# A change to a kernel

A Trainium2 kernel in raw Bass for eight cores. Each change is traced through the code before it is run; then its result is given, and at the end why.

## The inputs

From the reference program:

~~~python
D_MODEL = 1024
BATCH = 16
SEQ = 256
DEPTH = 4
DEC_BATCH = 4
DEC_SEQ = 2048
PAST_LEN = 512
GRID_W = 64
N_MIXERS = 2
N_CONV_LAYERS = (DEPTH + 1) // 2
N_NA_LAYERS = DEPTH // 2
CONV_WIDTH = D_MODEL
CONV_K = 31
N_HEADS = 16
HEAD_DIM = D_MODEL // N_HEADS
NA_WIDTH = N_HEADS * HEAD_DIM
NA_ROW_WIN = 8
NA_COL_WIN = 16
Q_BLOCK = 128
EPS = 1e-6
NEG_INF = -1e30
def setup_inputs(seed: int = 0) -> dict:
    key = jax.random.key(seed)
    ks = jax.random.split(key, 20)
    f32 = jnp.float32
    nrm = lambda k, shape, s: jax.random.normal(k, shape, f32) * s
    return {
        'x_prompt': nrm(ks[0], (BATCH, SEQ, D_MODEL), 1.0),
        'x_sample': nrm(ks[1], (DEC_BATCH, DEC_SEQ, D_MODEL), 1.0),
        'c': nrm(ks[2], (DEC_BATCH, D_MODEL), 1.0),
        'cache_k': nrm(ks[3], (DEC_BATCH, N_NA_LAYERS, PAST_LEN, N_HEADS, HEAD_DIM), 1.0),
        'cache_v': nrm(ks[4], (DEC_BATCH, N_NA_LAYERS, PAST_LEN, N_HEADS, HEAD_DIM), 1.0),
        'c_ctx': nrm(ks[5], (D_MODEL,), 1.0),
        'norm_g': 1.0 + nrm(ks[6], (DEPTH, D_MODEL), 0.02),
        'ada_w': nrm(ks[7], (DEPTH, D_MODEL, 3 * D_MODEL), 0.5 * D_MODEL ** -0.5),
        'ada_b': nrm(ks[8], (DEPTH, 3 * D_MODEL), 0.02),
        'conv_w_in': nrm(ks[9], (N_CONV_LAYERS, D_MODEL, 3 * CONV_WIDTH), D_MODEL ** -0.5),
        'conv_dw_w': nrm(ks[10], (N_CONV_LAYERS, CONV_K, CONV_WIDTH), CONV_K ** -0.5),
        'conv_dw_b': nrm(ks[11], (N_CONV_LAYERS, CONV_WIDTH), 0.02),
        'conv_ln_g': 1.0 + nrm(ks[12], (N_CONV_LAYERS, CONV_WIDTH), 0.02),
        'conv_ln_b': nrm(ks[13], (N_CONV_LAYERS, CONV_WIDTH), 0.02),
        'conv_w_out': nrm(ks[14], (N_CONV_LAYERS, CONV_WIDTH, D_MODEL), CONV_WIDTH ** -0.5),
        'na_w_in': nrm(ks[15], (N_NA_LAYERS, D_MODEL, 4 * NA_WIDTH), D_MODEL ** -0.5),
        'na_rpb': nrm(ks[16], (N_NA_LAYERS, N_HEADS, 2 * NA_ROW_WIN - 1, 2 * NA_COL_WIN - 1), 0.1),
        'na_w_out': nrm(ks[17], (N_NA_LAYERS, NA_WIDTH, D_MODEL), NA_WIDTH ** -0.5),
        'final_g': 1.0 + nrm(ks[18], (D_MODEL,), 0.02),
    }
~~~

## The kernel

This version passes the check below. Parts that the changes do not touch are left out, as marked.

~~~python
import numpy as np
from collections import defaultdict
from contextlib import ExitStack
import concourse.bass as bass
import concourse.mybir as mybir
from concourse.bass_utils import run_bass_kernel_spmd
F32 = mybir.dt.float32
BF16 = mybir.dt.bfloat16
ALU = mybir.AluOpType
AF = mybir.ActivationFunctionType
AX = mybir.AxisListType
NCORES = 8
DEPTH = 4
D = 1024
NCH = 8
GW = 64
TP = 512
SEQ = 256
CK = 31
PAST = 512
NEG = -30000.0
EPS = 1e-6
class Tally:
    def __init__(self, nc, stack, known):
        self.nc, self.stack, self.known = nc, stack, known
        self.sems, self.count, self.at = {}, defaultdict(int), {}
    def sem(self, kind):
        if kind not in self.sems:
            self.sems[kind] = self.stack.enter_context(self.nc.semaphore("s_" + kind))
        return self.sems[kind]
    def mark(self, kind, *event, by=1):
        self.count[kind] += by
        self.at[(kind, *event)] = self.count[kind]
        return self.sem(kind), by
    def need(self, kind, *event):
        return self.sem(kind), self.known[(kind, *event)]
class Once:
    def __init__(self, eng):
        self.eng, self.seen = eng, {}
    def wait_ge(self, sem, value):
        if value > self.seen.get(sem.name, 0):
            self.seen[sem.name] = value
            self.eng.wait_ge(sem, value)
SPAN = [1584, 1568, 1296, 1280, 1024]
T0 = [0, 512, 1024, 1296, 0]
TEND = [512, 1024, 1296, 1584, 512]
LAG = 5
NU4 = 5
def tiles(l):
    return [ti for ti in range(4) if T0[ti] < SPAN[l]] + [4]
def width(l, ti):
    return 512 if ti == 4 else min(TEND[ti], SPAN[l]) - T0[ti]
def units_of(l):
    out = [("p", p, qb) for p in range(2) for qb in range(SEQ // 64)]
    out += [("s", i, cb) for i in range(SPAN[l + 1] // 256) for cb in range(4)]
    if SPAN[l + 1] % 256:
        out.append(("x", SPAN[l + 1] // 256, 0))
    return out
UNITS = {l: units_of(l) for l in (1, 3)}
def local_keys(unit):
    return SEQ if unit[0] == "p" or unit[1] == 0 else 384
def v_quads(l):
    ng = SPAN[l] // 256
    out = [[(w, g) for g in range(4)] for w in (0, 3)]
    out.append([(w, g) for w in (0, 3) for g in range(4, ng)])
    if SPAN[l] % 256:
        out.append([(2, None)])
    out.append([(4, b) for b in range(4)])
    return out
def spread_norm(l, ti):
    return l in (0, DEPTH) or ti == 4
# ... lines 72 to 76 left out
    def ada_load():
        if ada_at["load"] < len(ada_items):
            add(("adaload",) + ada_items[ada_at["load"]][1:])
            ada_at["load"] += 1
# ... lines 81 to 93 left out
    def ada_until(l):
        while ada_at["use"] < len(ada_items) and ada_items[ada_at["use"]][1] <= l:
            ada_step()
    def mods(l, ti):
        return [("mod" if l < DEPTH else "fin", l, ti, c) for c in range(NCH)]
# ... lines 99 to 141 left out
    def stat(l, ti, c):
        out = [("sq", l, ti, c)]
        if c >= 2:
            out.append(("sqm", l, ti, c - 2))
        if c == NCH - 1:
            out += [("sqm", l, ti, c - 1), ("sqm", l, ti, c), ("rstd", l, ti)]
        return out
# ... lines 149 to 201 left out
    def proj(l, n):
        out = []
        for ti in tiles(l)[:-1]:
            out.append(("k", l, n, ti))
            if ti in tiles(l + 1):
                out.append(("q", l, n, ti))
        out += [("v", l, n, i) for i in range(len(v_quads(l)) - 1)]
        out.append(("vwin", l, n))
        return out, [("k", l, n, 4), ("q", l, n, 4), ("v", l, n, len(v_quads(l)) - 1)]
# ... lines 211 to 218 left out
        def whole(item):
            if item[0] in "qkv":
                add(("ph", l, item, 0))
                add(("ph", l, item, 1))
            add(item)
        whole(own[0])
        add(("rspread", l, 4))
        for it in own[1:3]:
# ... lines 227 to 229 left out
        for it in own[3:] + prompt:
# ... lines 231 to 233 left out
        def unit(what, k):
            if 0 <= k < last:
                add((what, l) + every[k])
# ... lines 237 to 292 left out
    def stats(*which):
        return [it for ti in which for c in range(NCH) for it in stat(0, ti, c)]
# ... lines 295 to 299 left out
    before = {k: mods(0, ti) for k, ti in enumerate(tl)}
    before[0] = [("rspread", 0, 0)] + before[0]
# ... lines 302 to 309 left out
        before, behind = {2: left}, {0: [("rspread", l + 1, 4)]}
    order.extend(left)
    return order
def bank_plan(order):
    plan, freed = {}, {}
    ring = defaultdict(int)
    def take(b, *event):
        before = freed.get(b)
        freed[b] = event
        return b, before
    def turn(banks, *event):
        ring[banks] += 1
        return take(banks[ring[banks] % len(banks)], *event)
    for it in order:
        what, l = it[0], it[1]
        key = it[1:]
        if what == "ada":
            plan[it] = [take(7, "mods", *key)]
        elif what == "sqm" and it[3] == 0:
            plan[it] = [take(7, "cmp", l, it[2])]
        elif what == "sqm":
            plan[it] = [(7, None)]
        elif what == "ab":
            plan[it] = [turn((0, 1, 2, 3), "u", *key), turn((0, 1, 2, 3), "u", *key)]
        elif what == "conv":
            plan[it] = [turn((4, 5), "lsq", *key)]
        elif what == "lsum":
            plan[it] = [take(6, "ln_var", l, tiles(l + 1)[-1])] if it[2:] == (0, tiles(l)[0]) else [(6, None)]
        elif what == "z":
            plan[it] = [turn((0, 1, 2), "zgate", *key)]
        elif what == "rspread":
            plan[it] = [take(4 + tiles(0).index(it[2]) % 2 if l == 0 else 6, "scaled", *key, NCH - 1)]
        elif what == "spread":
            plan[it] = [take(b, "lnb_fill", *key) for b in ((3, 4) if it[2] == tiles(l + 1)[0] else (5, 7))]
        elif what == "out":
            plan[it] = [turn((3, 4, 5), "x", *key)]
        elif what in ("q", "k", "v"):
            event = {"q": "qt", "k": "kout" if it[3] == 4 else "kt", "v": "vout" if it[3] == len(v_quads(l)) - 1 else "v"}[what]
            event = (event,) + key
            if what == "v" and v_quads(l)[it[3]][0][0] == 2:
                event = ("vx",) + key[:2]
            plan[it] = [turn((0, 1, 2, 3, 4, 5, 7), *event) if it[2] == 0 else take(7, *event)]
        elif what == "qk":
            b = 2 * ((it[2] * len(UNITS[l]) + it[3]) % 2)
            plan[it] = [take(b, "p", *key), take(b + 1, "p", *key)]
        elif what == "pt":
            plan[it] = [take(4 + (it[2] * len(UNITS[l]) + it[3]) % 2, "ptc", *key)]
        elif what == "pv":
            plan[it] = [take(6, "onorm", *key)]
        elif what == "ot":
            b, before = take(4 + (it[2] * len(UNITS[l]) + it[3]) % 2, "attended", *key)
            plan[it] = [(b, before if before[0] == "attended" else None)]
    return plan
NT = 4
NTR = 2
def slot_plan(order):
    plan, freed, at = {}, {}, 0
    tr_plan, tr_freed, tr_at = {}, {}, 0
    zg_plan, zg_freed, zg_at = {}, {}, 0
    def take(*event):
        nonlocal at
        t, at = at % NT, at + 1
        before = freed.get(t)
        freed[t] = (event[0] + str(t),) + event[1:] if event[0].endswith("_out") else event
        return t, before
    for it in order:
        what, key = it[0], it[1:]
        if what == "mod":
            plan[it] = [take("h", *key)]
        elif what == "fin":
            plan[it] = [take("y_out", *key)]
        elif what == "ab":
            plan[it] = [take("u", *key)]
        elif what == "z" and it[1] % 2 == 0:
            plan[it] = [take("gated", *key)]
            zg_plan[it] = zg_at % 4, zg_freed.get(zg_at % 4)
            zg_freed[zg_at % 4] = ("gated",) + key
            zg_at += 1
        elif what == "z":
            plan[it] = [take("gated", *key)]
        elif what == "k" and it[3] == 4:
            plan[it] = [take("k_out", *key)]
# ... lines 392 to 399 left out
def build_program(known):
    nc = bass.Bass("TRN2", target_bir_lowering=False)
    order = work_order()
    plan = bank_plan(order)
    temps, tr_slot, zg_slot = slot_plan(order)
    def din(name, shape):
        return nc.dram_tensor(name, list(shape), F32, kind="ExternalInput").ap()
    def dout(name, shape):
        return nc.dram_tensor(name, list(shape), F32, kind="ExternalOutput").ap()
# ... lines 409 to 430 left out
    us_d = nc.dram_tensor("us", [2, NCH, 128, 15 + SPAN[0]], BF16, kind="Internal").ap()
    up_d = nc.dram_tensor("up", [2, NCH, 128, 558], BF16, kind="Internal").ap()
    rs_d = nc.dram_tensor("rs", [DEPTH + 1, 5, 512], F32, kind="Internal").ap()
    ms_d = nc.dram_tensor("ms", [2, 5, 1024], F32, kind="Internal").ap()
    with ExitStack() as st:
        T = Tally(nc, st, known)
        mark, need = T.mark, T.need
        place = {"at": 16512}
        def sb(name, shape, dt, at=None):
            n = -(-int(np.prod(shape[1:])) * (4 if dt == F32 else 2) // 32) * 32
            if at is None:
                at, place["at"] = place["at"], place["at"] + n
            assert at + n <= 229368
            return nc.alloc_sbuf_tensor_at(name, list(shape), dt, offset=at)
        XT = {ti: sb("X%d" % ti, [128, NCH, TEND[ti] - T0[ti]], F32) for ti in (0, 1, 2, 4)}
        HS = sb("HS", [128, NCH, SPAN[0]], BF16)
        HP = sb("HP", [128, NCH, TP], BF16)
        g_at = place["at"]
        GT = {ti: sb("G%d" % ti, [128, NCH, min(TEND[ti], SPAN[1]) - T0[ti]], BF16) for ti in (0, 1, 2, 4)}
        IDB = sb("IDB", [128, 128], BF16)
        IDF = sb("IDF", [128, 128], F32)
        HALF = sb("HALF", [128, 32], BF16)
        ONES = sb("ONES", [128, 1], BF16)
        POWS = sb("POWS", [128, 8], F32)
        CV = sb("CV", [128, NCH, 2], F32)
        SCT = sb("SCT", [128, NCH, 2], BF16)
        PV = sb("PVEC", [128, 11, NCH], F32)
        ADAB = sb("ADAB", [128, 4, 24], F32)
        TAPS = sb("TAPS", [128, NCH, 32], F32)
        MODS = sb("MODS", [128, 4, 2, 24], F32)
        AMOD = sb("AMOD", [128, 4, 2, NCH], F32)
        TT = [sb("T%d" % k, [128, 512], F32) for k in range(NT)]
        t_at = place["at"]
        TR = [sb("TR%d" % k, [128, 512], F32) for k in range(NTR)]
        q_at = place["at"]
        SQ = [sb("SQ%d" % k, [128, 512], BF16) for k in range(2)]
        LSQ = [sb("LSQ%d" % k, [128, 512], BF16) for k in range(2)]
        ZG = [sb("ZG%d" % k, [128, 512], BF16) for k in range(2)] + LSQ
        CMP = sb("CMP", [128, 5, 4], F32)
        RST = sb("RST", [128, 4], F32)
        MST = sb("MST", [128, 5, 2, 4], F32)
        ADAW = [sb("ADAW%d" % k, [128, NCH, 256], BF16) for k in range(2)]
        STS = sb("ST", [128, 8, 4], F32)
        ST = [STS[:, k, :] for k in range(8)]
        e_at = place["at"]
        XT[3] = sb("X3", [128, NCH, 288], F32)
        GT[3] = sb("G3", [128, NCH, 272], BF16)
        r_at = place["at"]
        ADA0 = [sb("ADA0_%d" % k, [128, NCH, 256], BF16, (g_at + 4096 * k) if k < 7 else r_at) for k in range(8)]
        WZ = {0: [sb("WZC%d" % k, [128, NCH, 512], BF16, r_at + 8192 * k) for k in range(2)],
              1: [sb("WZN%d" % k, [128, NCH, 512], BF16, r_at + 12416 * k) for k in range(2)]}
        WO = {0: [sb("WOC%d" % k, [128, NCH, 512], BF16, r_at + 16384 + 8192 * k) for k in range(2)],
              1: [sb("WON%d" % k, [128, NCH, 512], BF16, r_at + 21632 + 8192 * k) for k in range(2)]}
        CAB = [sb("CAB%d" % k, [128, NCH, 256], BF16, r_at + 8192 + 4096 * k) for k in range(2)]
        U4 = [sb("U4_%d" % k, [128, 4, 570], BF16, r_at + (16384 + 4576 * k if k < 4 else 43008)) for k in range(NU4)]
        UP = sb("UP", [128, 558], BF16, r_at + 34688)
        US0 = sb("US0", [128, 527], BF16, r_at + 35808)
        US = [sb("US%d" % k, [128, 512], BF16, r_at + 36864 + 1024 * k) for k in range(2)]
        DG = [sb("DG%d" % k, [128, 32, 32], BF16, r_at + 38912 + 2048 * k) for k in range(2)]
        LNB = [sb("LNB%d" % k, [128, 2 * 512], F32, r_at + 32768 + 4096 * k) for k in range(2)]
        NWP = [sb("NWP%d" % k, [128, NCH, 384], BF16, r_at + (41984, 17152)[k]) for k in range(2)]
        QT, KT, VW, QX = [], [], [], []
# ... lines 493 to 497 left out
        QP = sb("QP", [128, 8, 128], BF16, t_at)
        KP = sb("KP", [128, TP], BF16, r_at + 15104)
        VP = sb("VP", [128, 4, 128], BF16, r_at + 16128)
        KC = [sb("KC%d" % k, [128, PAST], BF16, r_at + 33024 + 2048 * k) for k in range(2)]
        VC = [sb("VC%d" % k, [128, 4, 128], BF16, r_at + 33024 + 2048 * k + 1024) for k in range(2)]
        TM = [sb("TM0", [128, 1920], BF16, r_at + 37120), sb("TM1", [128, 1920], BF16, e_at)]
        PB = [sb("P%d" % k, [128, 896], BF16, e_at + 3840 + 1792 * k) for k in range(3)]
        PT = [sb("PT%d" % k, [128, 7, 128], BF16, e_at + 9216 + 1792 * k) for k in range(2)]
        OS = [sb("OS%d" % k, [128, 128], BF16, e_at + 12800 + 256 * k) for k in range(3)]
        assert 12800 + 768 <= r_at - e_at and r_at + 48128 <= 229368
        PS = [st.enter_context(nc.psum_tensor("PS%d" % k, [128, 1024], F32)) for k in range(4)]
        def bank(b, n=512):
            return PS[b // 2][:, (b % 2) * 512:(b % 2) * 512 + n]
        def pt_bank(b):
            return bank(b).bitcast(BF16)
        def hid(ti, c, nt):
            return HP[:, c, :] if ti == 4 else HS[:, c, T0[ti]:T0[ti] + nt]
        def key_tokens(l, ti):
            return {0: (0, 512, 0), 1: (512, 512, 512), 2: (1024, 256, 1024), 3: (1296, 288, 1280)}[ti]
        def by_strip(ap):
            return ap.rearrange("p (g s r c) -> p g r s c", s=8, r=4, c=8)
        def by_row(ap):
            return ap.rearrange("p (g r s c) -> p g r s c", s=8, r=4, c=8)
# ... lines 521 to 536 left out
        def row_pieces(l, ti, nt, dst, src):
            if ti == 4 or l % 2 == 0:
                return [(dst[:, 0:nt], src[:, 0:nt])]
            m = nt // 256 * 256
            out = [(by_row(dst[:, g:g + 256])[:, 0], by_strip(src[:, g:g + 256])[:, 0]) for g in range(0, m, 256)]
            return out + ([(dst[:, m:nt], src[:, m:nt])] if nt > m else [])
        def keys_of(unit):
            kind, i, cb = unit
            v = (0, 1, 1, 2)[cb]
            strip = (0, 1, 3, 4)[cb]
            return (strip, 0, 2, 1152 + 256 * v) if i == 0 else (strip, i - 1, 3, 384 * v)
        def chunks_of(n, unit):
            kind, i, cb = unit
            if kind == "p":
                return [(VP, 2 * i + x) for x in range(2)]
            out = [(VW[n % 2], 24 if g == 6 else 6 * cb + g) for g in range(max(i - 1, 0), i + 2)]
            return out + [(VC[n % 2], x) for x in range(4)]
        def key_count(unit):
            return local_keys(unit) + (0 if unit[0] == "p" else PAST)
        def slot_of(l, n, u):
            return n * len(UNITS[l]) + u
        def unit_at(l, k):
            return divmod(k, len(UNITS[l]))
        sq_order = [it[1:] for it in order if it[0] == "sq"]
# ... lines 561 to 563 left out
        def tile_before(l, ti):
            return tiles(l)[tiles(l).index(ti) - 1]
        def us_prev(l, n, ti):
            if ti == 3:
                return n, 1
            return n - 1, (3 if ti == 1 and 3 in tiles(l) else ti)
        def last_out(l):
            return l, tiles(l + 1)[-1], NCH - 1
        def q_pieces(ti, n, nt):
            out = []
            for lo in (0, 64):
                if ti == 4:
                    out.append((lo, 0, 512, QP[lo:lo + 64, :, lo:lo + 64]))
                    continue
                m, b = nt // 64 * 64, T0[ti] // 64
                out.append((lo, 0, m, QT[n % 2][lo:lo + 64, b:b + m // 64, lo:lo + 64]))
                if nt > m:
                    out.append((lo, m, nt, QX[n % 2][lo:lo + 64, lo:lo + 64].rearrange("p (s r c) -> p s r c", s=2, c=8)[:, :, 0, :]))
            return out
        def tensor_program():
            pe, w = nc.tensor, Once(nc.tensor)
            def open_bank(it, x=0):
                b, emptied = plan[it][x]
                if emptied:
                    w.wait_ge(*need(*emptied))
                return b
            def token_sums(b, at, src, nt, c):
                for j in range(4):
                    ins = pe.matmul(bank(b)[0:nt // 4, at + j:at + j + 1], lhsT=src[:, j:nt:4], rhs=ONES[:],
                                    start=(c == 0 and j == 0), stop=(c == NCH - 1 and j == 3))
                return ins
            def project(b, wt, col, ti, nt, part=range(NCH)):
                for c in part:
                    ins = pe.matmul(bank(b, nt), lhsT=wt[:, c, col:col + 128], rhs=hid(ti, c, nt), start=(c == 0), stop=(c == NCH - 1))
                return ins
            w.wait_ge(*need("consts"))
            for it in order:
# ... lines 601 to 730 left out
                elif what == "qk":
# ... lines 732 to 740 left out
                    else:
# ... lines 742 to 748 left out
                        if kind == "x":
                            for x in range(ng):
                                pe.matmul(bank(b)[:, 128 + 128 * x:256 + 128 * x], lhsT=q_of, rhs=KT[s][:, 256 * (g0 + x):256 * (g0 + x) + 128],
                                          start=False, stop=(x == ng - 1))
                        else:
                            k_of = KT[s][:, 0:1536].rearrange("p (g k) -> p g k", k=256)[:, g0:g0 + ng, 32 * strip:32 * strip + 128]
                            pe.matmul(bank(b)[:, 512 - nk:512], lhsT=q_of, rhs=k_of, start=False, stop=True)
                        ins = pe.matmul(bank(b + 1)[:, :], lhsT=q_of, rhs=KC[s][:, :], start=True, stop=True)
                    ins.then_inc(*mark("s_ps", l, n, u))
                elif what == "pt":
                    _, l, n, u = it
                    k = slot_of(l, n, u)
                    chunks = chunks_of(n, UNITS[l][u])
                    w.wait_ge(*need("p", l, n, u))
                    b = open_bank(it)
                    for x in range(len(chunks)):
                        ins = pe.transpose(pt_bank(b)[:, x * 128:(x + 1) * 128], PB[k % 3][:, x * 128:(x + 1) * 128], IDB[:])
                    ins.then_inc(*mark("pt_ps", l, n, u))
                elif what == "pv":
                    _, l, n, u = it
                    unit = UNITS[l][u]
                    k = slot_of(l, n, u)
                    chunks = chunks_of(n, unit)
                    if unit[0] == "p":
                        w.wait_ge(*need("vp", l, n))
                    else:
                        w.wait_ge(*need("v", l, n, 2))
                        if unit[0] == "x":
                            w.wait_ge(*need("vx", l, n))
                        w.wait_ge(*need("vwin_in%d" % (n % 2), l, n))
                        w.wait_ge(*need("vc_in%d" % (n % 2), l, n))
                    w.wait_ge(*need("ptc", l, n, u))
                    b = open_bank(it)
                    if k >= 1:
                        w.wait_ge(*need("onorm1", l, *unit_at(l, k - 1)))
                    for x, (vt, vb) in enumerate(chunks):
                        ins = pe.matmul(bank(b)[:, 0:128], lhsT=PT[k % 2][:, x, :], rhs=vt[:, vb, :], start=(x == 0), stop=(x == len(chunks) - 1))
                    ins.then_inc(*mark("o_ps", l, n, u))
                elif what == "ot":
                    _, l, n, u = it
                    k = slot_of(l, n, u)
                    w.wait_ge(*need("onorm", l, n, u))
                    w.wait_ge(*need("onorm1", l, n, u))
                    b = open_bank(it)
                    for x in range(2):
                        ins = pe.matmul(bank(b)[:, 448:512], lhsT=OS[k % 3][:], rhs=IDB[:, 64 * x:64 * x + 64], start=(x == 0), stop=(x == 1))
                    ins.then_inc(*mark("ot_ps", l, n, u))
        def scalar_program():
            act, w = nc.scalar, Once(nc.scalar)
            def open_temp(it, x=0):
                t, emptied = temps[it][x]
                if emptied:
                    w.wait_ge(*need(*emptied))
                return TT[t]
            w.wait_ge(*need("aux"))
            act.activation(out=SCT[:], in_=CV[:], func=AF.Silu).then_inc(*mark("sct"))
            squares = 0
            for it in order:
                what, l = it[0], it[1]
                if what == "sq":
                    _, l, ti, c = it
                    nt = width(l, ti)
                    if l == 0:
                        w.wait_ge(*need("x_in%d" % ti))
                    else:
                        w.wait_ge(*need("x", l - 1, ti, c))
                    if squares >= 2:
                        w.wait_ge(*need("sq_used", *sq_order[squares - 2]))
                    act.activation(out=SQ[c % 2][:, :nt], in_=XT[ti][:, c, 0:nt], func=AF.Square).then_inc(*mark("square", l, ti, c))
                    squares += 1
                elif what == "mod":
# ... lines 820 to 822 left out
                    for dst, src in h_pieces(l, ti, c, nt, TT[temps[it][0][0]][:, :nt]):
                        ins = act.activation(out=dst, in_=src, func=AF.Identity, bias=MODS[:, l, ti // 4, c:c + 1], scale=1.0)
                    ins.then_inc(*mark("h", l, ti, c))
                elif what == "ab":
# ... lines 827 to 829 left out
                    t = open_temp(it)
                    act.activation(out=t[:, :nt], in_=bank(plan[it][1][0], nt), func=AF.Tanh, scale=0.5).then_inc(*mark("tanh", l, n, ti))
                elif what == "conv":
                    _, l, n, ti = it
                    nt = width(l + 1, ti)
                    w.wait_ge(*need("conv_ps", l, n, ti))
                    act.activation(out=GT[ti][:, n, 0:nt], in_=bank(plan[it][0][0], nt), func=AF.Identity, bias=PV[:, 5 + l // 2, n:n + 1],
                                   scale=1.0).then_inc(*mark("conv", l, n, ti))
                    k = conv_order.index((l, n, ti))
                    if k >= 2:
# ... lines 840 to 842 left out
                    act.activation(out=LSQ[k % 2][:, 0:nt], in_=bank(plan[it][0][0], nt), func=AF.Square, bias=PV[:, 5 + l // 2, n:n + 1],
                                   scale=1.0).then_inc(*mark("lsq", l, n, ti))
                elif what == "z":
                    _, l, ti, n = it
# ... lines 847 to 859 left out
                    if l % 2 == 0:
                        w.wait_ge(*need("normed", l, ti, n))
                        t = TT[temps[it][0][0]]
                        act.activation(out=t[:, :nt], in_=t[:, :nt], func=AF.Silu, bias=PV[:, 9 + l // 2, n:n + 1],
                                       scale=PV[:, 7 + l // 2, n:n + 1]).then_inc(*mark("ln_silu", l, ti, n))
                elif what == "q":
                    _, l, n, ti = it
# ... lines 867 to 873 left out
                elif what == "k":
# ... lines 875 to 877 left out
                    if ti == 4:
                        act.activation(out=KP[:, :], in_=ps, func=AF.Copy).then_inc(*mark("kt", l, n, 4))
                        t = open_temp(it)
                        act.activation(out=t[:], in_=ps, func=AF.Copy).then_inc(*mark("kout", l, n, 4))
                    else:
                        _, nt, at = key_tokens(l, ti)
                        m = nt // 256 * 256
                        ins = act.activation(out=KT[n % 2][:, at:at + m], in_=ps[:, 0:m], func=AF.Copy)
                        if nt > m:
                            w.wait_ge(*need("qpad0", l))
                            ins = act.activation(out=KT[n % 2][:, 1536:1664].rearrange("p (s r c) -> p s r c", s=4, c=8)[:, :, 0, :],
                                                 in_=ps[:, m:nt].rearrange("p (s c) -> p s c", c=8), func=AF.Copy)
                        ins.then_inc(*mark("kt", l, n, ti))
                elif what == "v" and it[3] == len(v_quads(l)) - 1:
                    _, l, n, qd = it
                    ps = bank(plan[it][0][0])
                    w.wait_ge(*need("v_ps", l, n, qd))
                    act.activation(out=VP[:].rearrange("p b f -> p (b f)"), in_=ps, func=AF.Copy).then_inc(*mark("vp", l, n))
                    t = open_temp(it)
                    act.activation(out=t[:], in_=ps, func=AF.Copy).then_inc(*mark("vout", l, n, qd))
                elif what == "v" and v_quads(l)[it[3]][0][0] != 2:
                    _, l, n, qd = it
                    quad = v_quads(l)[qd]
                    ps = bank(plan[it][0][0])
                    w.wait_ge(*need("v_ps", l, n, qd))
                    if n >= 2:
                        w.wait_ge(*need("vwin_in%d" % (n % 2), l, n - 2))
                    for win in sorted({b[0] for b in quad}):
                        gs = [b[1] for b in quad if b[0] == win]
                        lo = 128 * quad.index((win, gs[0]))
                        ins = act.activation(out=VW[n % 2][:, 6 * win + gs[0]:6 * win + gs[-1] + 1, :].rearrange("p b f -> p (b f)"),
                                             in_=ps[:, lo:lo + 128 * len(gs)], func=AF.Copy)
                    ins.then_inc(*mark("v", l, n, qd))
                elif what == "onorm":
                    _, l, n, u = it
                    k = slot_of(l, n, u)
                    w.wait_ge(*need("o_ps", l, n, u))
                    w.wait_ge(*need("inv", l, n, u))
                    w.wait_ge(*need("qpad0", l))
                    if k >= 3:
                        w.wait_ge(*need("ot_ps", l, *unit_at(l, k - 3)))
                    act.activation(out=OS[k % 3][0:64, 0:64], in_=bank(6)[0:64, 0:64], func=AF.Copy,
                                   scale=ST[k % 8][0:64, 3:4]).then_inc(*mark("onorm", l, n, u))
                elif what == "exp":
                    _, l, n, u = it
                    unit = UNITS[l][u]
                    k = slot_of(l, n, u)
                    nk = key_count(unit)
                    lo = 512 - local_keys(unit)
                    w.wait_ge(*need("max", l, n, u))
                    if k >= 3:
                        w.wait_ge(*need("pt_ps", l, *unit_at(l, k - 3)))
                    act.activation(out=PB[k % 3][:, 0:nk], in_=PS[k % 2][:, lo:lo + nk], func=AF.Exp, bias=ST[k % 8][:, 1:2], scale=1.0,
                                   accum_out=ST[k % 8][:, 2:3]).then_inc(*mark("p", l, n, u))
        def vector_program():
            dve, w = nc.vector, Once(nc.vector)
            def open_temp(it, x=0):
                t, emptied = temps[it][x]
                if emptied:
                    w.wait_ge(*need(*emptied))
                return TT[t]
            dve.memset(ONES[:], 1.0 / D)
            dve.memset(POWS[:, 0:1], -1.0)
            dve.memset(POWS[:, 1:5], -0.5).then_inc(*mark("consts"))
            w.wait_ge(*need("aux"))
            for it in order:
                what, l = it[0], it[1]
                if what == "adasum":
                    blk = it[2]
                    ps = bank(7, 4).rearrange("p (n v) -> p v n", v=2)
                    w.wait_ge(*need("ada_ps", l, blk))
                    dve.tensor_tensor(out=MODS[:, l, :, 2 * blk:2 * blk + 2], in0=ps,
                                      in1=ADAB[:, l, 2 * blk:2 * blk + 2].unsqueeze(1).to_broadcast([128, 2, 2]), op=ALU.add).then_inc(*mark("mods", l, blk))
                elif what == "amod":
# ... lines 952 to 955 left out
                elif what == "rstd":
# ... lines 957 to 960 left out
                    if k >= 1:
                        w.wait_ge(*need("rst", *stat_order[k - 1]))
                    dve.tensor_scalar(out=CMP[0:q, 0, :], in0=bank(7)[0:q, 0:4], scalar1=EPS, scalar2=None, op0=ALU.add).then_inc(*mark("cmp", l, ti))
                elif what in ("mod", "fin"):
                    _, l, ti, c = it
# ... lines 966 to 979 left out
                    dve.scalar_tensor_tensor(out=t[:, :nt], in0=XT[ti][:, c, 0:nt], scalar=(AMOD[:, l, ti // 4, c:c + 1] if l < DEPTH else PV[:, 4, c:c + 1]),
                                             in1=rstd, op0=ALU.mult, op1=ALU.mult).then_inc(*mark("scaled", l, ti, c))
                elif what == "ab":
                    _, l, n, ti = it
# ... lines 984 to 1002 left out
                elif what == "lnstat":
# ... lines 1004 to 1008 left out
                    if l > 0:
                        w.wait_ge(*need("ms_out", l - 2, tiles(l - 1)[-1]))
                    dve.tensor_copy(out=MST[0:q, x, 0, :], in_=bank(6)[0:q, y:y + 4]).then_inc(*mark("ln_mean", l, ti))
                    w.wait_ge(*need("ln_mean", l, ti))
                    dve.tensor_tensor(out=CMP[0:q, x, :], in0=MST[0:q, x, 0, :], in1=MST[0:q, x, 0, :], op=ALU.mult).then_inc(*mark("mean_sq", l, ti))
                    w.wait_ge(*need("mean_sq", l, ti))
                    dve.scalar_tensor_tensor(out=CMP[0:q, x, :], in0=bank(6)[0:q, y + 4:y + 8], scalar=EPS, in1=CMP[0:q, x, :], op0=ALU.add,
# ... lines 1016 to 1023 left out
                elif what == "z" and l % 2 == 0:
# ... lines 1025 to 1028 left out
                    w.wait_ge(*need("centred", l, ti, n))
                    dve.tensor_tensor(out=t[:, :nt], in0=t[:, :nt], in1=LNB[x][:, nt:2 * nt], op=ALU.mult).then_inc(*mark("normed", l, ti, n))
                elif what == "gate":
                    _, l, ti, n = it
# ... lines 1033 to 1038 left out
                    else:
                        w.wait_ge(*need("attended", l, NCH - 1, len(UNITS[l]) - 1))
                        left, right = GT[ti][:, n, 0:nt], TT[temps[z][0][0]]
                    dve.tensor_tensor(out=GT[ti][:, n, 0:nt], in0=left[:, :nt], in1=right[:, :nt], op=ALU.mult).then_inc(*mark("gated", l, ti, n))
                elif what == "out":
                    _, l, ti, m = it
# ... lines 1045 to 1047 left out
                    dve.scalar_tensor_tensor(out=XT[ti][:, m, 0:nt], in0=bank(plan[it][0][0], nt), scalar=MODS[:, l, ti // 4, 16 + m:17 + m],
                                             in1=XT[ti][:, m, 0:nt], op0=ALU.mult, op1=ALU.add).then_inc(*mark("x", l, ti, m))
                elif what == "v" and v_quads(l)[it[3]][0][0] == 2:
                    _, l, n, qd = it
                    ps = bank(plan[it][0][0])
                    w.wait_ge(*need("v_ps", l, n, qd))
                    w.wait_ge(*need("qpad0", l))
                    if n >= 2:
                        w.wait_ge(*need("o_ps", l, n - 2, len(UNITS[l]) - 1))
                    for s in range(4):
                        ins = dve.tensor_copy(out=VW[n % 2][32 * s:32 * s + 8, 24, :], in_=ps[32 * s:32 * s + 8, 0:128])
                    ins.then_inc(*mark("vx", l, n))
                elif what == "max":
                    _, l, n, u = it
                    unit = UNITS[l][u]
                    k = slot_of(l, n, u)
                    lo = 512 - local_keys(unit)
                    w.wait_ge(*need("s_ps", l, n, u))
                    if k >= 8:
                        w.wait_ge(*need("onorm", l, *unit_at(l, k - 8)))
                    dve.tensor_reduce(out=ST[k % 8][:, 1:2], in_=PS[k % 2][:, lo:lo + key_count(unit)], axis=AX.X, op=ALU.max,
                                      negate=True).then_inc(*mark("max", l, n, u))
                elif what == "ptcopy":
                    _, l, n, u = it
                    k = slot_of(l, n, u)
                    m = len(chunks_of(n, UNITS[l][u]))
                    w.wait_ge(*need("pt_ps", l, n, u))
                    if k >= 2:
                        w.wait_ge(*need("o_ps", l, *unit_at(l, k - 2)))
                    dve.tensor_copy(out=PT[k % 2][:, 0:m, :].rearrange("p m q -> p (m q)"),
                                    in_=pt_bank(4 + k % 2)[:, 0:128 * m]).then_inc(*mark("ptc", l, n, u))
                elif what == "onorm":
                    _, l, n, u = it
                    k = slot_of(l, n, u)
                    w.wait_ge(*need("o_ps", l, n, u))
                    w.wait_ge(*need("inv", l, n, u))
                    w.wait_ge(*need("qpad0", l))
                    if k >= 3:
                        w.wait_ge(*need("ot_ps", l, *unit_at(l, k - 3)))
                    dve.tensor_scalar(out=OS[k % 3][64:128, 64:128], in0=bank(6)[64:128, 64:128], scalar1=ST[k % 8][64:128, 3:4], scalar2=None,
                                      op0=ALU.mult).then_inc(*mark("onorm1", l, n, u))
                elif what == "gout":
                    _, l, n, u = it
                    kind, i, cb = UNITS[l][u]
                    w.wait_ge(*need("ot_ps", l, n, u))
                    ps = bank(4 + slot_of(l, n, u) % 2)[:, 448:512]
                    if kind == "p":
                        ins = dve.tensor_copy(out=GT[4][:, n, 256 * i + 64 * cb:256 * i + 64 * cb + 64], in_=ps)
                    elif kind == "x":
                        ins = dve.tensor_copy(out=GT[2][:, n, 256:272].rearrange("p (s c) -> p s c", c=8),
                                              in_=ps.rearrange("p (s r c) -> p s r c", s=2, c=8)[:, :, 0, :])
                    else:
                        rows = GT[i // 2][:, n, i % 2 * 256:i % 2 * 256 + 256].rearrange("p (r s c) -> p r s c", r=4, c=8)
                        ins = dve.tensor_copy(out=rows[:, :, 2 * cb:2 * cb + 2, :], in_=ps.rearrange("p (s r c) -> p r s c", r=4, c=8))
                    ins.then_inc(*mark("attended", l, n, u))
        def gpsimd_program():
            pool, w = nc.gpsimd, Once(nc.gpsimd)
            pool.dma_start(out=IDB[:], in_=ident_d).then_inc(*mark("idb", by=16))
            pool.dma_start(out=HALF[:], in_=half_d).then_inc(*mark("idb", by=16))
            for it in order:
                what, l = it[0], it[1]
                if what == "adaload":
                    blk = it[2]
                    if l == 0 and blk < 8:
                        pool.dma_start(out=ADA0[blk][:], in_=ada_w_d[l, blk]).then_inc(*mark("ada0_in%d" % blk, by=16))
                    else:
                        k = 12 * l + blk - 8
                        if k >= 2:
                            w.wait_ge(*need("ada_ps", (k + 6) // 12, (k + 6) % 12))
                        pool.dma_start(out=ADAW[k % 2][:], in_=ada_w_d[l, blk]).then_inc(*mark("ada_in%d" % (k % 2), l, blk, by=16))
                elif what == "xload":
                    ti = it[2]
                    pool.dma_start(out=XT[ti][:, :, 0:width(0, ti)], in_=xt_d[ti]).then_inc(*mark("x_in%d" % ti, by=16))
                elif what == "cab":
                    _, l, n = it
                    if n >= 2:
                        w.wait_ge(*need("ab_ps", l, n - 2, 4))
                    elif l > 0 and n == 0:
                        w.wait_ge(*need("o_ps", l - 1, NCH - 2, len(UNITS[l - 1]) - 1))
                    elif l > 0:
                        w.wait_ge(*need("z_ps", l - 1, tiles(l)[-1], NCH - 1))
                    pool.dma_start(out=CAB[n % 2][:], in_=cab_d[l // 2 * 8 + n]).then_inc(*mark("cab_in%d" % (n % 2), l, n, by=16))
                elif what == "upad":
                    if l > 0:
# ... lines 1132 to 1136 left out
                elif what == "taps":
# ... lines 1138 to 1142 left out
                    elif l > 0:
                        w.wait_ge(*need("max", l - 1, NCH - 1, len(UNITS[l - 1]) - 1))
                        w.wait_ge(*need("taps_in"))
                    pool.tensor_tensor(out=DG[n % 2][:], in0=HALF[:].unsqueeze(1).to_broadcast([128, 32, 32]),
                                       in1=TAPS[:, n, :].unsqueeze(2).to_broadcast([128, 32, 32]), op=ALU.mult).then_inc(*mark("taps", l, n))
                elif what == "wz":
                    _, l, blk = it
# ... lines 1150 to 1157 left out
                    elif blk == 0:
                        w.wait_ge(*need("o_ps", l, NCH - 2, len(UNITS[l]) - 1))
                    else:
                        w.wait_ge(*need("v_ps", l, NCH - 1, len(v_quads(l)) - 1))
                        w.wait_ge(*need("o_ps", l, NCH - 1, 2 * SEQ // 64 - 1))
                    src = cz_d[l // 2] if l % 2 == 0 else nz_d[l // 2]
                    pool.dma_start(out=WZ[l % 2][blk][:], in_=src[blk]).then_inc(*mark("wz_in%d" % blk, l, by=16))
                elif what == "wo":
                    _, l, blk = it
                    if l % 2 == 0:
                        w.wait_ge(*need("conv_ps", l, NCH - 1, 4))
                    else:
                        w.wait_ge(*need("o_ps", l, NCH - 1, len(UNITS[l]) - 1))
                    src = cwout_d[l // 2] if l % 2 == 0 else nwout_d[l // 2]
                    pool.dma_start(out=WO[l % 2][blk][:], in_=src[blk]).then_inc(*mark("wo_in%d" % blk, l, by=16))
                elif what == "z" and l % 2 == 0:
                    _, l, ti, n = it
# ... lines 1175 to 1181 left out
                    if emptied:
                        w.wait_ge(*need(*emptied))
                    pool.tensor_tensor(out=TT[t][:, :nt], in0=GT[ti][:, n, 0:nt], in1=LNB[x][:, 0:nt], op=ALU.subtract).then_inc(*mark("centred", l, ti, n))
                elif what == "lnstat":
                    _, l, ti = it
                    q, x = width(l + 1, ti) // 4, tiles(l + 1).index(ti)
                    w.wait_ge(*need("ln_var", l, ti))
                    pool.tensor_tensor(out=MST[0:q, x, 1, :], in0=CMP[0:q, x, :], in1=POWS[0:q, 1:5], op=ALU.pow).then_inc(*mark("mst", l, ti))
                elif what == "rstd":
                    _, l, ti = it
                    q = width(l, ti) // 4
                    w.wait_ge(*need("cmp", l, ti))
                    k = stat_order.index((l, ti))
                    if k >= 1:
                        w.wait_ge(*need("rspread_ps" if spread_norm(*stat_order[k - 1]) else "rs_out", *stat_order[k - 1]))
                    pool.tensor_tensor(out=RST[0:q, :], in0=CMP[0:q, 0, :], in1=POWS[0:q, 1:5], op=ALU.pow).then_inc(*mark("rst", l, ti))
                elif what == "nwp":
                    _, l, n = it
                    if n == 0:
                        w.wait_ge(*need("conv_ps", l - 1, NCH - 1, 4))
                    elif n == 1:
                        w.wait_ge(*need("out_ps", *last_out(l - 1)))
                    else:
                        w.wait_ge(*need("v_ps", l, n - 2, len(v_quads(l)) - 1))
                    pool.dma_start(out=NWP[n % 2][:], in_=nwp_d[l // 2 * 8 + n]).then_inc(*mark("nwp_in%d" % (n % 2), l, n, by=16))
                elif what == "qpad":
                    w.wait_ge(*need("out_ps", *last_out(l - 1)))
                    pool.memset(QT[0][:], 0.0)
                    pool.memset(QX[0][:], 0.0)
                    for k in range(3):
                        pool.memset(OS[k][:], 0.0)
                    for k in range(2):
                        pool.memset(KT[k][:, 1536:1664], 0.0)
                        ins = pool.memset(VW[k][:, 24, :], 0.0)
                    ins.then_inc(*mark("qpad0", l))
                elif what == "qpad1":
                    w.wait_ge(*need("sq_used", l, 4, NCH - 1))
                    w.wait_ge(*need("gated", l - 1, 4, NCH - 1))
                    pool.memset(QT[1][:], 0.0)
                    pool.memset(QX[1][:], 0.0).then_inc(*mark("qpad1", l))
                    w.wait_ge(*need("scaled", l, tiles(l)[-2], NCH - 1))
                    pool.memset(QP[:], 0.0).then_inc(*mark("qpad_p", l))
                elif what == "ctx":
                    _, l, n = it
                    s = n % 2
                    if n == 0:
                        w.wait_ge(*need("out_ps", *last_out(l - 1)))
                    elif n == 1:
                        w.wait_ge(*need("h", l, 3 if l == 1 else 2, NCH - 1))
                        w.wait_ge(*need("out_ps", *last_out(l - 1)))
                        w.wait_ge(*need("x", *last_out(l - 1)))
                    else:
                        w.wait_ge(*need("max", l, n - 2, len(UNITS[l]) - 1))
                        w.wait_ge(*need("o_ps", l, n - 2, len(UNITS[l]) - 1))
                    pool.dma_start(out=KC[s][:], in_=ckT_d[l // 2, n * 128:(n + 1) * 128, :]).then_inc(*mark("kc_in%d" % s, l, n, by=16))
                    pool.dma_start(out=VC[s][:], in_=cv_d[l // 2].rearrange("(b p) f -> p b f", p=128)[:, :, n * 128:(n + 1) * 128]).then_inc(
                        *mark("vc_in%d" % s, l, n, by=16))
                    pool.dma_start(out=TM[s][:], in_=tm_d[l // 2, n]).then_inc(*mark("tm_in%d" % s, l, n, by=16))
                elif what == "exp":
                    _, l, n, u = it
                    k = slot_of(l, n, u)
                    w.wait_ge(*need("p", l, n, u))
                    pool.tensor_tensor(out=ST[k % 8][:, 3:4], in0=ST[k % 8][:, 2:3], in1=POWS[:, 0:1], op=ALU.pow).then_inc(*mark("inv", l, n, u))
        def sync_program():
            sp, w = nc.sync, Once(nc.sync)
# ... lines 1247 to 1253 left out
            for it in order:
# ... lines 1255 to 1317 left out
                elif what == "vwin":
# ... lines 1319 to 1321 left out
                    if n >= 2:
                        w.wait_ge(*need("o_ps", l, n - 2, len(UNITS[l]) - 1))
                    elif n == 0:
                        w.wait_ge(*need("out_ps", *last_out(l - 1)))
# ... lines 1326 to 1349 left out
            for kind, count in ends.items():
                w.wait_ge(T.sem(kind), count)
        tensor_program()
        scalar_program()
# ... lines 1354 to 1357 left out
_NAMES = ["x_prompt", "x_sample", "c", "cache_k", "cache_v", "c_ctx", "norm_g", "ada_w", "ada_b",
          "conv_w_in", "conv_dw_w", "conv_dw_b", "conv_ln_g", "conv_ln_b", "conv_w_out",
          "na_w_in", "na_rpb", "na_w_out", "final_g"]
def _fm(v):
    return np.ascontiguousarray(np.asarray(v, np.float32).reshape(NCH, 128).T)
def _window_table(na_rpb, odd, q_group, k_group, groups):
    def strips(g, n, c0, s):
        g, s, r, c = np.meshgrid(4 * (g + np.arange(n)), c0 + 8 * np.arange(s), np.arange(4), np.arange(8), indexing="ij")
        return (g + r).reshape(-1), (s + c).reshape(-1)
    out = []
    for cb, c0 in ((0, 0), (1, 8), (3, 32)):
# ... lines 1369 to 1377 left out
def _bias_tables(na_rpb, odd):
    t = np.concatenate([_window_table(na_rpb, odd, 2, 1, 3), _window_table(na_rpb, odd, 0, 0, 2)], axis=-1)
    return np.ascontiguousarray(t.reshape(2, 8, 128, 1920))
def _taps(dw, odd):
    w = np.zeros((2, 32, D), np.float32)
    w[:, :CK] = dw[:, ::-1] if odd else dw
    return np.ascontiguousarray(w.reshape(2, 8, 4, NCH, 4, 32).transpose(2, 5, 0, 3, 1, 4).reshape(128, 2, NCH, 32))
def _blocks(w, n):
    m, _, cols = w.shape
    return np.ascontiguousarray(w.reshape(m, NCH, 128, cols // n, n).transpose(0, 3, 2, 1, 4))
def _tile(x):
    return np.ascontiguousarray(x.T.reshape(NCH, 128, x.shape[0]).transpose(1, 0, 2))
def make_in_maps(inp):
# ... lines 1391 to 1397 left out
    half = np.ascontiguousarray(np.tile(0.5 * np.eye(32, dtype=np.float32), (4, 1)))
# ... lines 1399 to 1443 left out
_CACHE = {}
def program():
    known = build_program(defaultdict(lambda: 0))[1]
    return build_program(dict(known))[0]
def kernel(**inputs):
    if "nc" not in _CACHE:
        _CACHE["nc"] = program()
    nc = _CACHE["nc"]
    in_maps = make_in_maps(inputs)
    res = run_bass_kernel_spmd(nc, in_maps, core_ids=list(range(NCORES)))
    return assemble(res.results)
~~~

## The check

Each version is built for the chip and then run in the instruction-level simulator with its race detector on. The run must end, and the outputs must be finite and agree with the reference within bounds. A version can fail by a data race, a semaphore race, a deadlock, NaN or inf, wrong values, a read of memory that it has not written, or a refusal by the build. The simulator fills memory that was never written with NaN and refuses most reads of bytes that still belong to an earlier tile.

## Change 1, to the kernel above

~~~diff
--- before.py
+++ after.py
@@ -779,8 +779,6 @@
                         w.wait_ge(*need("vc_in%d" % (n % 2), l, n))
                     w.wait_ge(*need("ptc", l, n, u))
                     b = open_bank(it)
-                    if k >= 1:
-                        w.wait_ge(*need("onorm1", l, *unit_at(l, k - 1)))
                     for x, (vt, vb) in enumerate(chunks):
                         ins = pe.matmul(bank(b)[:, 0:128], lhsT=PT[k % 2][:, x, :], rhs=vt[:, vb, :], start=(x == 0), stop=(x == len(chunks) - 1))
                     ins.then_inc(*mark("o_ps", l, n, u))
@@ -788,11 +786,8 @@
                     _, l, n, u = it
                     k = slot_of(l, n, u)
                     w.wait_ge(*need("onorm", l, n, u))
-                    w.wait_ge(*need("onorm1", l, n, u))
                     b = open_bank(it)
-                    for x in range(2):
-                        ins = pe.matmul(bank(b)[:, 448:512], lhsT=OS[k % 3][:], rhs=IDB[:, 64 * x:64 * x + 64], start=(x == 0), stop=(x == 1))
-                    ins.then_inc(*mark("ot_ps", l, n, u))
+                    pe.transpose(pt_bank(b)[:, 896:1024], OS[k % 3][:], IDB[:]).then_inc(*mark("ot_ps", l, n, u))
         def scalar_program():
             act, w = nc.scalar, Once(nc.scalar)
             def open_temp(it, x=0):
@@ -913,11 +908,10 @@
                     k = slot_of(l, n, u)
                     w.wait_ge(*need("o_ps", l, n, u))
                     w.wait_ge(*need("inv", l, n, u))
-                    w.wait_ge(*need("qpad0", l))
                     if k >= 3:
                         w.wait_ge(*need("ot_ps", l, *unit_at(l, k - 3)))
-                    act.activation(out=OS[k % 3][0:64, 0:64], in_=bank(6)[0:64, 0:64], func=AF.Copy,
-                                   scale=ST[k % 8][0:64, 3:4]).then_inc(*mark("onorm", l, n, u))
+                    act.activation(out=OS[k % 3][:], in_=bank(6)[:, 0:128], func=AF.Copy,
+                                   scale=ST[k % 8][:, 3:4]).then_inc(*mark("onorm", l, n, u))
                 elif what == "exp":
                     _, l, n, u = it
                     unit = UNITS[l][u]
@@ -1076,29 +1070,20 @@
                         w.wait_ge(*need("o_ps", l, *unit_at(l, k - 2)))
                     dve.tensor_copy(out=PT[k % 2][:, 0:m, :].rearrange("p m q -> p (m q)"),
                                     in_=pt_bank(4 + k % 2)[:, 0:128 * m]).then_inc(*mark("ptc", l, n, u))
-                elif what == "onorm":
-                    _, l, n, u = it
-                    k = slot_of(l, n, u)
-                    w.wait_ge(*need("o_ps", l, n, u))
-                    w.wait_ge(*need("inv", l, n, u))
-                    w.wait_ge(*need("qpad0", l))
-                    if k >= 3:
-                        w.wait_ge(*need("ot_ps", l, *unit_at(l, k - 3)))
-                    dve.tensor_scalar(out=OS[k % 3][64:128, 64:128], in0=bank(6)[64:128, 64:128], scalar1=ST[k % 8][64:128, 3:4], scalar2=None,
-                                      op0=ALU.mult).then_inc(*mark("onorm1", l, n, u))
                 elif what == "gout":
                     _, l, n, u = it
                     kind, i, cb = UNITS[l][u]
                     w.wait_ge(*need("ot_ps", l, n, u))
-                    ps = bank(4 + slot_of(l, n, u) % 2)[:, 448:512]
-                    if kind == "p":
-                        ins = dve.tensor_copy(out=GT[4][:, n, 256 * i + 64 * cb:256 * i + 64 * cb + 64], in_=ps)
-                    elif kind == "x":
-                        ins = dve.tensor_copy(out=GT[2][:, n, 256:272].rearrange("p (s c) -> p s c", c=8),
-                                              in_=ps.rearrange("p (s r c) -> p s r c", s=2, c=8)[:, :, 0, :])
-                    else:
-                        rows = GT[i // 2][:, n, i % 2 * 256:i % 2 * 256 + 256].rearrange("p (r s c) -> p r s c", r=4, c=8)
-                        ins = dve.tensor_copy(out=rows[:, :, 2 * cb:2 * cb + 2, :], in_=ps.rearrange("p (s r c) -> p r s c", r=4, c=8))
+                    for lo in (0, 64):
+                        ps = pt_bank(4 + slot_of(l, n, u) % 2)[lo:lo + 64, 896 + lo:960 + lo]
+                        if kind == "p":
+                            ins = dve.tensor_copy(out=GT[4][lo:lo + 64, n, 256 * i + 64 * cb:256 * i + 64 * cb + 64], in_=ps)
+                        elif kind == "x":
+                            ins = dve.tensor_copy(out=GT[2][lo:lo + 64, n, 256:272].rearrange("p (s c) -> p s c", c=8),
+                                                  in_=ps.rearrange("p (s r c) -> p s r c", s=2, c=8)[:, :, 0, :])
+                        else:
+                            rows = GT[i // 2][lo:lo + 64, n, i % 2 * 256:i % 2 * 256 + 256].rearrange("p (r s c) -> p r s c", r=4, c=8)
+                            ins = dve.tensor_copy(out=rows[:, :, 2 * cb:2 * cb + 2, :], in_=ps.rearrange("p (s r c) -> p r s c", r=4, c=8))
                     ins.then_inc(*mark("attended", l, n, u))
         def gpsimd_program():
             pool, w = nc.gpsimd, Once(nc.gpsimd)
@@ -1208,8 +1193,6 @@
                     w.wait_ge(*need("out_ps", *last_out(l - 1)))
                     pool.memset(QT[0][:], 0.0)
                     pool.memset(QX[0][:], 0.0)
-                    for k in range(3):
-                        pool.memset(OS[k][:], 0.0)
                     for k in range(2):
                         pool.memset(KT[k][:, 1536:1664], 0.0)
                         ins = pool.memset(VW[k][:, 24, :], 0.0)
~~~

### Trace

1. The diff, in order.
   - PE `pv`: the wait on `onorm1` of unit k-1 goes (bank 6).
   - PE `ot`: the wait on `onorm1` of unit k goes. Two fp32 matmuls into `bank(b)[:, 448:512]` become one bf16 `pe.transpose` into `pt_bank(b)[:, 896:1024]` (banks 4 and 5).
   - ACT `onorm`: the wait on `qpad0` goes. The copy grows from `[0:64, 0:64]` to all of `OS[k % 3]`, with scale `ST[k % 8][:, 3:4]`.
   - DVE `onorm` goes entirely: waits on `o_ps`, `inv`, `qpad0` and `ot_ps` of k-3, plus the `onorm1` increment.
   - DVE `gout`: one copy becomes two, for `lo` in 0 and 64.
   - Pool `qpad`: the three `OS` memsets go.

2. Do the numbers still mean the same? In the old code `OS` was block diagonal: rows 0-63 held head 0 in columns 0-63, and rows 64-127 held head 1 in columns 64-127. The two matmuls gave out[f, q] = OS[q, f] + OS[64+q, f], and the zeros removed the cross terms. Now `OS` is full, and the transpose gives out[f, j] = OS[j, f]. For `lo` = 0, `gout` takes partitions 0-63 and columns 896-959, which is head 0. For `lo` = 64 it takes partitions 64-127 and columns 960-1023, which is head 1. The off-diagonal blocks are never read, so the layout is right.

3. Is every element of `OS` written before PE reads it? `act.activation(out=OS[k % 3][:], in_=bank(6)[:, 0:128]` covers 128 by 128. The `pv` matmuls write `bank(b)[:, 0:128]` from a 128-column `PT` chunk and a 128-wide V block, so the source is fully written. All 128 row scales were in use before, half by ACT and half by DVE. The memsets are therefore not needed, and no unwritten byte is read.

4. Are the operands legal? `pt_bank(b)` views 512 fp32 as 1024 bf16, and columns 896-1023 are bytes 1792-2047, inside one bank. At most 7 chunks (3 local and 4 cache) of `pt` fill columns 0-895, so the bytes do not overlap. Input, identity and output are bf16. The Trainium skill's PSUM page says a transpose of 2-byte elements writes pairs into 4-byte words and never accumulates. The start of 896 is even and the run is 128 long at unit step, so each element lands at its own address. The bits it clears matter to nobody, because the other occupants of the bank are transposes.

5. Shapes of `gout`. For "p", the source is [64, 64] and the destination is 64 columns of `GT[4][lo:lo+64]`. For "x", 64 columns split into s=2, r=4, c=8, and r=0 leaves 2 by 8; `GT[2]` is min(1296, 1568) - 1024 = 272 wide, so 256:272 gives 16. For "s", r=4 and c=8 leave s=2, against the two strips `2*cb:2*cb+2`. Each copy has one PSUM input, with equal start partitions on both sides. The single increment sits on the second copy, behind the first on strict-FIFO DVE, so `attended` follows both.

6. Bank 6 without `onorm1`. `plan[it] = [take(6, "onorm", *key)]` makes `pv` of unit k wait for `onorm` of unit k-1. That ACT read is now the only read of bank 6 here. For k = 0 the earlier owner's event is waited on; after the last unit the next taker of bank 6 waits on the last `onorm`. DVE no longer touches the bank, so the wait covers everything.

7. `OS` slot reuse. At k = 3, ACT waits `ot_ps` of unit 0 before rewriting `OS[0]`. At k = 0, 1 and 2 there is no such wait, and `qpad0` is gone too. What lives under `OS`? It starts at `e_at + 12800`. `XT[3]` takes 8*288*4 = 9216 bytes and `GT[3]` 8*272*2 = 4352, so `GT[3]` covers 9216-13567 and contains `OS` at 12800-13567. Could ACT overwrite `GT[3]` while layer 0's out matmuls still read it?

8. Follow that for layer 1, unit 0. ACT waits `o_ps` of this unit, incremented by the `pv` matmul. The matmuls that read `GT[3]` come earlier on PE, and the TensorE page says MATMULs start and complete in program order. DVE's `gated` writes to `GT[3]` precede those matmuls through the event they consume. For layer 3, the earlier readers of `OS` are layer 1's `ot` instructions, also earlier on PE. `tiles(2)` and `tiles(3)` leave out tile 3, so no later `GT[3]` use intervenes. The `o_ps` wait replaces what `qpad0` gave.

9. The `ST` ring. DVE `max` at k = 8 waits `onorm` of unit 0, and ACT is now the sole reader of column 3. Pool's `inv` at k = 8 waits `p`, which follows `max`. The ACT read itself waits `inv`. Closed.

10. Did PE need the DVE progress that `onorm1` carried? `ot` opens its bank with `before if before[0] == "attended" else None`, so a `ptc` owner is not waited on there. When that owner is this unit's `ptc`, `pv` of the same unit already waited on it. When `pt` of a later unit is the last to take the bank before `ot` of unit k, the owner is that unit's `ptc`, and this line does not keep DVE from reading the bank while PE writes it. The old `onorm1` wait might have ordered that copy if DVE issued it earlier.

11. Which case holds depends on the interleaving in the left-out lines of the unit schedule. Three `OS` buffers are consistent with `pv` of k+2 preceding `ot` of k, in which case `w.wait_ge(*need("ptc", l, n, u))` for k+2 covers the copy of k+2. The printed lines do not settle it, so this stays a possible bank conflict rather than a shown one.

12. Other lost waits. `vx` on DVE keeps its own `qpad0` and `o_ps` waits; ACT `k` keeps `qpad0` for the padded keys. `ptcopy` keeps `o_ps` of k-2. The write of `GT` in `gout` waits `ot_ps`, so it follows the PE readers. No printed line still names `onorm1`, so no lookup in `known` fails. No new wait is added anywhere, so no new cycle can arise.

13. Weighing. Values, coverage, alignment and buffer reuse all hold in the printed lines. The riskiest new access is the unguarded full write of `OS` over `GT[3]`, closed by `w.wait_ge(*need("o_ps", l, n, u))` and PE order. The one remaining danger is the bank 4/5 overlap of `ot` with a later `ptcopy`, which would be a data race. The forecast is that the version passes.

Verdict before the run: it passes the check (chance of passing: 75 in 100).

### Result

The version passed the check. It also gave the right result on a Trainium2 chip.

## Why change 1 passed

A near version failed with a data race:

~~~text
PsumBankConflict: PSUM bank conflict (core 0): Activation READ(PS3) and the earlier PE WRITE(PS3) both use PSUM bank 6, partitions 0-31, and nothing orders them: the earlier instruction is PE instruction #3890 and engine Activation is only synchronized with PE instructions through #3885.
Prior Instruction I-4484 :  PE Matmult out=[dt.float32@PS3_set+128:[[1024, 128], [1, 128]]] in=[dt.bfloat16@VP_128_set+128:[[512, 128], [1, 128]], dt.bfloat16@PT1_139_set+128:[[896, 128], [1, 128]]] start_tensor_calc=False stop_tensor_calc=True tile_size=(128, 128) tile_position=(0, 0)  update:S[s_o_ps]++1
[cut]
~~~

From that version to this one:

~~~diff
--- before.py
+++ after.py
@@ -356,5 +356,5 @@
             plan[it] = [take(4 + (it[2] * len(UNITS[l]) + it[3]) % 2, "ptc", *key)]
         elif what == "pv":
-            plan[it] = [(6, take(60 + (it[2] * len(UNITS[l]) + it[3]) % 2, "onorm", *key)[1])]
+            plan[it] = [take(6, "onorm", *key)]
         elif what == "ot":
             b, before = take(4 + (it[2] * len(UNITS[l]) + it[3]) % 2, "attended", *key)
@@ -781,5 +781,5 @@
                     b = open_bank(it)
                     for x, (vt, vb) in enumerate(chunks):
-                        ins = pe.matmul(bank(b)[:, 128 * (k % 2):128 * (k % 2) + 128], lhsT=PT[k % 2][:, x, :], rhs=vt[:, vb, :], start=(x == 0), stop=(x == len(chunks) - 1))
+                        ins = pe.matmul(bank(b)[:, 0:128], lhsT=PT[k % 2][:, x, :], rhs=vt[:, vb, :], start=(x == 0), stop=(x == len(chunks) - 1))
                     ins.then_inc(*mark("o_ps", l, n, u))
                 elif what == "ot":
@@ -911,5 +911,5 @@
                     if k >= 3:
                         w.wait_ge(*need("ot_ps", l, *unit_at(l, k - 3)))
-                    act.activation(out=OS[k % 3][:], in_=bank(6)[:, 128 * (k % 2):128 * (k % 2) + 128], func=AF.Copy,
+                    act.activation(out=OS[k % 3][:], in_=bank(6)[:, 0:128], func=AF.Copy,
                                    scale=ST[k % 8][:, 3:4]).then_inc(*mark("onorm", l, n, u))
                 elif what == "exp":
~~~

The change leaves ACT as the only reader of the attention output in bank 6, so the handoff of that bank in the attention units is now between PE and ACT alone. The line that keeps it is `plan[it] = [take(6, "onorm", *key)]`: through `open_bank`, `pv` of each unit waits for `onorm` of the unit before, so no matmul writes bank 6 while ACT copies from it. ACT in turn waits on `o_ps` of its own unit.

The near version keyed the same event on `60 + ... % 2`, two pseudo-banks, so `pv` waited only for `onorm` two units back, and put the two units in column halves `128 * (k % 2)`. The bytes were disjoint but the bank was one. Its message says so: an ACT read and a PE write at PS3+128 "both use PSUM bank 6, partitions 0-31, and nothing orders them", ACT being synchronized with PE only through #3885, not #3890.

The rule is in the message and in the Trainium skill's PSUM page: two engines must be ordered per bank and 32-partition quadrant, disjoint columns included. The passing version also gave the right result on a chip; the near version on a chip is not run.

The trace in hindsight. Step 6 decided it: it quotes the `take(6, "onorm", *key)` plan and finds that `pv` of unit k waits for `onorm` of k-1, which is what the near version loses. The last step ranks the `OS` write over `GT[3]` as the riskiest new access instead; the near version shows bank 6 to be a real risk, and step 6 had closed it. Two sentences hold only for the attention units: outside them `conv` and `out` also take banks 4 and 5, against step 4's "the other occupants of the bank are transposes", and DVE's `lnstat` reads bank 6, against step 6's "DVE no longer touches the bank". Steps 10 and 11 left a possible conflict in banks 4 and 5 between `ot` and a later `ptcopy`, resting on the left-out unit schedule; the simulator's race detector reported none in this version, and the chip run gave the right result but does not by itself prove the ordering.

To carry over. When a change alters which engines read a PSUM bank, check that each new PE write waits for the last read of the whole bank and quadrant, since splitting units into separate columns of one bank does not separate them.
